# A change to a kernel

A Trainium2 kernel in raw Bass. Each change is traced through the code before it is run; then its result is given, and at the end why.

## The inputs

From the reference program:

~~~python
D_MODEL = 2048
BATCH = 1
SEQ = 512
DEPTH = 1
DEC_BATCH = 8
DEC_SEQ = 8
PAST_LEN = 4096
PAGE_SIZE = 128
A_HEAD = 64
A_WIDTH = D_MODEL // 2
A_HEADS = A_WIDTH // A_HEAD
A_DECAY_LORA = 64
A_ICL_LORA = 64
A_GATE_LORA = 160
A_GN_EPS = 64e-5
B_HEADS = 8
B_QK_HEAD = (D_MODEL // 2) // B_HEADS
B_V_HEAD = 2 * B_QK_HEAD
B_QK_WIDTH = B_HEADS * B_QK_HEAD
B_V_WIDTH = B_HEADS * B_V_HEAD
RET_CHUNK = 128
ROT_BASE = 10000.0
N_KEYS = 128
N_EXPERTS = N_KEYS * N_KEYS
PEER_HEADS = 8
PEER_QDIM = 256
PEER_TOPK = 16
PEER_BLOCK = 128
NORM_EPS = 1e-6
SHIFT_W = 3 * A_WIDTH + A_DECAY_LORA + A_ICL_LORA + A_GATE_LORA
A_SPLITS = [A_WIDTH, 2 * A_WIDTH, 3 * A_WIDTH, 3 * A_WIDTH + A_DECAY_LORA,
            3 * A_WIDTH + A_DECAY_LORA + A_ICL_LORA]
IN_SPLITS = [SHIFT_W, SHIFT_W + B_QK_WIDTH, SHIFT_W + 2 * B_QK_WIDTH,
             SHIFT_W + 2 * B_QK_WIDTH + B_V_WIDTH, SHIFT_W + 2 * B_QK_WIDTH + 2 * B_V_WIDTH]
IN_W = IN_SPLITS[-1] + 2 * D_MODEL
def setup_inputs(seed: int = 0) -> dict:
    key = jax.random.key(seed)
    ks = jax.random.split(key, 32)
    def nrm(k, shape, scale):
        return jax.random.normal(k, shape, F32) * scale
    L = DEPTH
    return {
        'x_prompt': nrm(ks[0], (BATCH, SEQ, D_MODEL), 1.0),
        'x_sample': nrm(ks[1], (DEC_BATCH, DEC_SEQ, D_MODEL), 1.0),
        'state_shift': nrm(ks[2], (L, DEC_BATCH, SHIFT_W), 1.0),
        'state_wkv': nrm(ks[3], (L, DEC_BATCH, A_HEADS, A_HEAD, A_HEAD), 0.3),
        'state_ret': nrm(ks[4], (L, DEC_BATCH, B_HEADS, B_QK_HEAD, B_V_HEAD), 0.3),
        'norm1': 1.0 + nrm(ks[5], (L, D_MODEL), 0.02),
        'w_in': nrm(ks[6], (L, D_MODEL, IN_W), D_MODEL ** -0.5),
        'mu_shift': jax.random.uniform(ks[7], (L, SHIFT_W), F32),
        'w0': jax.random.uniform(ks[8], (L, A_WIDTH), F32, -4.0, 1.0),
        'w_w2': nrm(ks[9], (L, A_DECAY_LORA, A_WIDTH), 0.1 * A_DECAY_LORA ** -0.5),
        'a0': nrm(ks[10], (L, A_WIDTH), 0.1),
        'w_a2': nrm(ks[11], (L, A_ICL_LORA, A_WIDTH), 0.1 * A_ICL_LORA ** -0.5),
        'w_g2': nrm(ks[12], (L, A_GATE_LORA, A_WIDTH), A_GATE_LORA ** -0.5),
        'k_k': 0.85 + nrm(ks[13], (L, A_WIDTH), 0.05),
        'k_a': 1.0 + nrm(ks[14], (L, A_WIDTH), 0.05),
        'r_k': nrm(ks[15], (L, A_WIDTH), 0.1),
        'lnx_w': 1.0 + nrm(ks[16], (L, A_WIDTH), 0.02),
        'lnx_b': nrm(ks[17], (L, A_WIDTH), 0.02),
        'w_pa': nrm(ks[18], (L, A_WIDTH, D_MODEL), A_WIDTH ** -0.5),
        'w_pb': nrm(ks[19], (L, B_V_WIDTH, D_MODEL), B_V_WIDTH ** -0.5),
        'w_out': nrm(ks[20], (L, D_MODEL, D_MODEL), D_MODEL ** -0.5),
        'norm2': 1.0 + nrm(ks[21], (L, D_MODEL), 0.02),
        'peer_wq': nrm(ks[22], (L, D_MODEL, PEER_HEADS * PEER_QDIM), D_MODEL ** -0.5),
        'peer_keys': nrm(ks[23], (L, PEER_HEADS, 2, N_KEYS, PEER_QDIM // 2), (PEER_QDIM // 2) ** -0.5),
        'peer_u': nrm(ks[24], (L, N_EXPERTS, D_MODEL), D_MODEL ** -0.5),
        'peer_v': nrm(ks[25], (L, N_EXPERTS, D_MODEL), PEER_HEADS ** -0.5),
        'norm_f': 1.0 + nrm(ks[26], (D_MODEL,), 0.02),
    }
def setup_inputs(seed=0):
    import zlib
    import numpy as np
    out = dict(_drawn_inputs(seed))
    spreads = {}
    factors = {'w_w2': 6.602, 'lnx_w': 10.471, 'lnx_b': 10.995, 'norm_f': 24.264, 'norm2': 9.109}
    for name, (base, spread) in spreads.items():
        noise = np.random.default_rng([zlib.crc32(name.encode()), seed]).standard_normal(out[name].shape)
        drawn = base * np.exp(spread * noise) if base else spread * noise
        out[name] = jnp.asarray(drawn.astype(out[name].dtype))
    for name, factor in factors.items():
        out[name] = (out[name] * factor).astype(out[name].dtype)
    return out
~~~

## The kernel

This version passes the check below. Parts that the changes do not touch are left out, as marked.

~~~python
from contextlib import ExitStack
import numpy as np
import concourse.bass as bass
from concourse import mybir
F32 = mybir.dt.float32
F32R = mybir.dt.float32r
U32 = mybir.dt.uint32
ALU = mybir.AluOpType
ACT = mybir.ActivationFunctionType
AX = mybir.AxisListType
P = 128
D = 2048
DC = D // P
TP = 512
NSEQ, LSEQ = 8, 8
TS = NSEQ * LSEQ
T = TP + TS
HT = T // 2
HEAD = 64
PAIRS = 8
C = 64
NCH = T // C
GRP = 3
PAST = 4096
PH = 8
NK = 128
TOPK = 16
NTT = -(-T // P)
LEAST = -3.0e38
TC = 48
LORA = 288
# ... lines 32 to 40 left out
class Steps:
    def __init__(self, sem, names):
        self.sem, self.names, self.n = sem, {x: k + 1 for k, x in enumerate(names)}, len(names)
# ... lines 44 to 50 left out
    def step(self, name):
        assert self.names[name] == self.told % self.n + 1, (name, self.told)
        self.told += 1
# ... lines 54 to 67 stand in the diff
    return ap.rearrange("p (a b) -> p a b", a=2)
def project(pe, out, weight, act, k=DC):
    for c in range(k):
        for h in range(2):
            last = pe.matmul(out[:, h, :], weight[:, c, :], act[:, c, h * HT:(h + 1) * HT],
                             start=(c == 0), stop=(c == k - 1))
    return last
def project3(pe, out, wh, wl, ah, al, k=DC):
# ... lines 76 to 86 left out
def low(dve, out, whole, high):
    return dve.tensor_tensor(out, whole, high.bitcast(F32), ALU.subtract)
def norm_stage(nc, K, tag, src, dst, gain, load=None, store=None, parts=None):
    with ExitStack() as ctx:
        ld = [ctx.enter_context(nc.semaphore(tag + f"_loaded{q}")) for q in range(4)]
        sq = ctx.enter_context(nc.semaphore(tag + "_squared"))
        ss = ctx.enter_context(nc.semaphore(tag + "_summed"))
        ms = ctx.enter_context(nc.semaphore(tag + "_mean"))
        rs = ctx.enter_context(nc.semaphore(tag + "_rstd"))
        dn = ctx.enter_context(nc.semaphore(tag + "_normed"))
        st = ctx.enter_context(nc.semaphore(tag + "_stored"))
        hi = ctx.enter_context(nc.semaphore(tag + "_high"))
# ... lines 99 to 143 left out
def inverse_plan():
    return [
# ... lines 146 to 158 left out
        ("Z", "J", "B", "Z", None, None),
    ]
def rwkv_stage(nc, K, a):
    with ExitStack() as ctx:
        def sb(name, shape):
# ... lines 164 to 172 stand in the diff
        par = sb("par", [P, PAIRS, 10])
        lmu = sb("lmu", [P, 3])
# ... lines 175 to 183 left out
        zx = sb("zx", [P, 3, 1 + TP + NSEQ * (LSEQ + 1)])
        dif = sb("dif", [P, T])
        rs, ks, vs = sb("rs", [P, T]), sb("ks", [P, T]), sb("vs", [P, T])
        lo0, lo1, lo2 = sb("lo0", [P, T]), sb("lo1", [P, T]), sb("lo2", [32, T])
        kk, ksq, cs, cse = sb("kk", [P, T]), sb("ksq", [P, T]), sb("cs", [P, T]), sb("cse", [P, T])
        sg, at, winc, gg = sb("sg", [P, T]), sb("at", [P, T]), sb("winc", [P, T]), sb("gg", [P, T])
        kf, bb, rk = sb("kf", [P, T]), sb("bb", [P, T]), sg
# ... lines 191 to 203 stand in the diff
        so = sb("so", [P, NSEQ, HEAD])
        gm, gv = sb("gm", [P, NCH]), sb("gv", [P, NCH])
        oo = sb("oo", [P, T])
# ... lines 207 to 212 stand in the diff
        plan = inverse_plan()
        by_vector = ("F2", "D2", "DT")
        products = [(n, g) for n in range(len(plan)) for g in range(len(groups))]
        def label(n, g):
            return f"{g}_{plan[n][0]}"
# ... lines 218 to 221 left out
        chain = [f"{x}{c}" for c in range(NCH - 1) for x in "RUSY"]
        pe_s = Steps(sem("tensor"), ["w", "a", "g", "ss", "bon"] + [f"x{c}" for c in range(NCH)] + inv + chain
                     + ["sR", "s8", "sY", "sU", "sV", "sS", "yT"])
        v_s = Steps(sem("vector"), ["sh_r", "sh_k", "ksq", "sh_v", "cse", "max", "rp", "b", "pq", "bv"]
# ... lines 226 to 228 left out
        a_s = Steps(sem("scalar"), ["sg", "at", "gg", "rkk", "exp"]
                    + [f"tv{c}" for c in range(NCH)] + to_act
                    + [f"Y{c}" for c in range(NCH - 1)] + ["rstd"])
        p_s = Steps(sem("pool"), ["kp"])
        made, copied, gate_out = sem("tile_made"), sem("tile_copied"), sem("gate_stored")
        rows_in, rows_out = Steps(sem("rows_in"), "rkv"), Steps(sem("rows_out"), "rkv")
        stream = Stream(PAIRS, "rkv")
# ... lines 236 to 261 stand in the diff
        padz = sem("zeroed")
        Z = [K.ps[:, 0:2, 0:HT], K.ps[:, 2:4, 0:HT]]
        X = [K.ps[:, 4 + b, :] for b in range(4)]
        W, A = K.ps[:, 4:6, 0:HT], K.ps[:, 6:8, 0:HT]
# ... lines 266 to 268 left out
        def evacuate(act, z, src, n=P):
            cur, _, scur, _ = views(z, n)
            act.copy(cur[:, 0:HT], src[0:n, 0, :])
            act.copy(cur[:, HT:TP], src[0:n, 1, 0:TP - HT])
            return act.copy(scur, src[0:n, 1, TP - HT:HT].rearrange("p (b l) -> p b l", b=NSEQ))
# ... lines 274 to 291 left out
            return pool.tensor_copy(s[:, :, 0], shin[0:n, t, :])
        CONSTS = 16 * (7 + 2 * 6)
# ... lines 294 to 300 stand in the diff
            for h, r in enumerate(ROWS2):
                own = slice(C * h, C * h + C)
                sp.dma_start(medge[r, 0, 1, :], a["c_moff"][r, own]).then_inc(consts, 16)
# ... lines 304 to 329 stand in the diff
                    low_weights(i + 1)
                for t in range(per):
                    n = stream.first[i] + t
                    if t == per - 1 and i < PAIRS - 1:
                        sp.wait_ge(v_s.sem, v_s.of(i, "sS"))
# ... lines 335 to 337 left out
                    if x == "g":
                        sp.wait_ge(copied, n + 1)
                        sp.dma_start(K.gate_raw[j], gbuf[:, :]).then_inc(gate_out, 16)
            sp.wait_ge(gate_out, 16 * stream.gates)
        @block.gpsimd
        def _(pool):
# ... lines 344 to 349 left out
            pool.drain().then_inc(padz, 1)
            pool.wait_ge(consts, CONSTS)
            for t, n in ((0, P), (1, P), (2, 32)):
                if t == 2:
                    pool.wait_ge(lsh, 1)
# ... lines 355 to 364 stand in the diff
                for t, x in enumerate("rkv"):
                    pool.wait_ge(v_s.sem, v_s.of(i, "sh_" + x, 1))
                    first_rows(pool, zx[:, t, :], 3 * i + t).then_inc(rows_in.step(x), 1)
                    pool.drain()
                for t, x in enumerate("rkv"):
                    pool.wait_ge(copied, number(x, i) + 1)
                    last_rows(pool, zx[:, t, :], 3 * i + t).then_inc(rows_out.step(x), 1)
                    pool.drain()
            pool.wait_ge(lsh, 3)
            rows(0)
            for i in range(PAIRS):
                pool.wait_ge(v_s.sem, v_s.of(i, "rp"))
                pool.wait_ge(a_s.sem, a_s.of(i, "exp"))
                pool.tensor_tensor(kf[:, :], kf[:, :], cs[:, :], ALU.mult).then_inc(p_s.step("kp"), 1)
# ... lines 379 to 403 stand in the diff
                    act.wait_ge(v_s.sem, v_s.of(j, "sh_" + x, 1))
                    act.wait_ge(rows_out.sem, rows_out.of(j, x, 1))
                    evacuate(act, zx[:, "rkv".index(x), :], Z[n % 2]).then_inc(copied, 1)
# ... lines 407 to 419 stand in the diff
                act.wait_ge(pe_s.sem, pe_s.of(i, "a"))
                act.activation(halves(at[:, :]), A, ACT.Sigmoid, bias=par[:, i, 4:5]).then_inc(a_s.step("at"), 1)
                act.wait_ge(pe_s.sem, pe_s.of(i, "g"))
                act.wait_ge(v_s.sem, v_s.of(i, "oa", 1))
                act.copy(halves(gg[:, :]), W).then_inc(a_s.step("gg"), 1)
# ... lines 425 to 431 left out
                act.activation(cs[:, :], cs[:, :], ACT.Exp, scale=DECAY).then_inc(a_s.step("exp"), 1)
# ... lines 433 to 455 left out
                act.activation(gv[:, :], gv[:, :], ACT.Exp, scale=-0.5).then_inc(a_s.step("rstd"), 1)
# ... lines 457 to 465 left out
            act.wait_ge(shst, 16)
            act.wait_ge(stored, 48 * PAIRS + 48)
# ... lines 468 to 496 stand in the diff
                for h in range(2):
                    tt = slice(h * HT, (h + 1) * HT)
                    last = pe.matmul(W[:, h, :], low2[0:64, 0:P], lo0[0:64, tt], start=True, stop=True)
                last.then_inc(pe_s.step("w"), 1)
            def both(out, lhs, rhs, start=True, stop=True):
# ... lines 502 to 508 stand in the diff
            for i in range(PAIRS):
                fill(i, "w")
                pe.wait_ge(v_s.sem, v_s.of(i, "oa", 1))
                for h in range(2):
                    tt = slice(h * HT, (h + 1) * HT)
# ... lines 514 to 516 left out
                pe.wait_ge(a_s.sem, a_s.of(i, "sg"))
# ... lines 518 to 615 left out
                pe.wait_ge(v_s.sem, v_s.of(i, "sU"))
                both(X[1][:, 0:HEAD], xm[:, c, 1, :], uu[:, :], stop=False)
                both(X[1][:, 0:HEAD], xm[:, c, 3, :], v, start=False).then_inc(pe_s.step("sV"), 1)
# ... lines 619 to 621 left out
                both(X[0], k, cse[:, 0:NSEQ * HEAD], start=False).then_inc(pe_s.step("sS"), 1)
                fill(i, "sS")
                pe.wait_ge(v_s.sem, v_s.of(i, "yn"))
                for c in range(NCH):
                    last = both(X[2 + c // 5][:, C * (c % 5):C * (c % 5) + C], yn[:, c, :], eye[:, :])
                last.then_inc(pe_s.step("yT"), 1)
                if i < PAIRS - 1:
                    decay_rows(i + 1)
# ... lines 630 to 638 stand in the diff
            dve.wait_ge(padz, 1)
            eye3 = eye[:, :].unsqueeze(1)
            for i in range(PAIRS):
                def shifted(x, slot, mu, out):
                    dve.wait_ge(copied, number(x, i) + 1)
                    dve.wait_ge(rows_in.sem, rows_in.of(i, x))
# ... lines 645 to 656 stand in the diff
                dve.tensor_tensor(cse[:, :], cs[:, :], sg[:, :], ALU.subtract).then_inc(v_s.step("cse"), 1)
                dve.drain()
                dve.wait_ge(pe_s.sem, pe_s.of(i, "ss"))
                dve.tensor_scalar(halves(rk[:, :]), A, 1e-24, None, ALU.max).then_inc(v_s.step("max"), 1)
                dve.drain()
                dve.wait_ge(a_s.sem, a_s.of(i, "at"))
# ... lines 663 to 678 left out
                dve.tensor_tensor(pq[:, :, 1, :], by_chunk(rs), by_chunk(winc), ALU.mult).then_inc(v_s.step("pq"), 1)
                dve.wait_ge(pe_s.sem, pe_s.of(i, "bon"))
                dve.tensor_tensor(halves(ksq[:, :]), W, halves(vs[:, :]), ALU.mult).then_inc(v_s.step("bv"), 1)
                dve.drain()
                for c in range(NCH):
                    kind = c // (NCH - 1)
                    x = X[c % 2][:, 0:5 * C].rearrange("p (a b) -> p a b", a=5)
                    dve.wait_ge(pe_s.sem, pe_s.of(i, f"x{c}"))
                    dve.tensor_tensor(edge[:, c, :, :], x[:, 0:2, :], medge[:, kind, :, :], ALU.mult)
# ... lines 688 to 694 stand in the diff
                    name, _, _, to, plus, minus = plan[n]
                    s = slice(GRP * g, GRP * g + GRP)
                    src = X[j % 4][:, 0:GRP * C].rearrange("p (a b) -> p a b", a=GRP)
# ... lines 698 to 707 left out
                    elif name in by_vector:
                        dve.wait_ge(pe_s.sem, pe_s.of(i, label(n, g)))
                        dve.tensor_copy(mats[to][:, s, :], src).then_inc(v_s.step(label(n, g)), 1)
                dve.drain()
                dve.wait_ge(stored, 48 * i + 48)
                for c in range(NCH - 1):
# ... lines 714 to 719 left out
                    dve.wait_ge(pe_s.sem, pe_s.of(i, f"S{c}"))
                    end = C * c + C - 1
# ... lines 722 to 727 stand in the diff
                    dve.drain()
                    return dve.tensor_reduce(out, big[:, :, :].rearrange("p b v -> p v b"), AX.X, ALU.add)
# ... lines 730 to 733 left out
                dve.scalar_tensor_tensor(out=rn[:, :], in0=X[1][:, 0:HEAD], scalar=-1.0, in1=r1,
                                         op0=ALU.mult, op1=ALU.subtract).then_inc(v_s.step("s8"), 1)
                dve.drain()
                dve.wait_ge(pe_s.sem, pe_s.of(i, "sY"))
                own_rows(X[2], y1).then_inc(v_s.step("sY"), 1)
                dve.drain()
                dve.wait_ge(pe_s.sem, pe_s.of(i, "sU"))
                dve.tensor_copy(uu[:, :], X[3][:, 0:HEAD]).then_inc(v_s.step("sU"), 1)
# ... lines 742 to 746 left out
                dve.wait_ge(pe_s.sem, pe_s.of(i, "sV"))
                dve.tensor_tensor(yy[:, NCH - 1, :], X[1][:, 0:HEAD], y1, ALU.add).then_inc(v_s.step("sV"), 1)
# ... lines 749 to 762 left out
                dve.tensor_scalar(gv[:, :], gv[:, :], 1.0 / HEAD, GN_EPS, ALU.mult, ALU.add).then_inc(v_s.step("var"), 1)
                dve.wait_ge(pe_s.sem, pe_s.of(i, "sS"))
                last_w = winc[:, TP + LSEQ - 1:T:LSEQ].unsqueeze(2).broadcast_to([P, NSEQ, HEAD])
                dve.tensor_tensor(so[:, :, :], X[0].rearrange("p (b v) -> p b v", b=NSEQ), s0[:, :, :], ALU.add)
                dve.drain()
# ... lines 768 to 774 stand in the diff
                for b, lo, hi in ((0, 0, 5 * C), (1, 5 * C, T)):
                    dve.tensor_scalar(kk[:, lo:hi], X[2 + b][:, 0:hi - lo], par[:, i, 8:9], par[:, i, 9:10],
                                      ALU.mult, ALU.add)
                dve.drain()
                dve.tensor_tensor(kk[:, :], kk[:, :], ksq[:, :], ALU.add)
                dve.drain()
                dve.tensor_tensor(oo[:, :], kk[:, :], gg[:, :], ALU.mult).then_inc(v_s.step("oa"), 1)
                dve.drain()
# ... lines 783 to 788 stand in the diff
        def sem(name):
            return ctx.enter_context(nc.semaphore("ret_" + name))
        TILES = ["q", "k", "v0", "v1", "g0", "g1"]
        FILL = 4
        NT = NRC + 1
        raw = sb("w", [P, 2, DC, P])
        wh, wl = sb("wh", [P, 2, DC, P], F32R), sb("wl", [P, 2, DC, P], F32R)
# ... lines 796 to 814 left out
        tiles = [(x, 0) for x in TILES[:4]]
# ... lines 816 to 828 left out
        starts, ends, total = {}, {}, 0
# ... lines 830 to 834 left out
        def ended(i, x):
            return [4 + len(TILES) * i + t for t in ends[x]]
        pe_s = Steps(sem("tensor"), ["swq", "swk", "t0", "t1", "t2"]
                     + [f"s{c}" for c in range(NT)] + [x for c in range(NRC) for x in (f"o{c}", f"R{c}")]
                     + [f"o{NRC}"] + [f"RS{p}" for p in range(4)] + ["ss"])
        v_s = Steps(sem("vector"), ["q", "k"] + [f"s{c}" for c in range(NT)]
# ... lines 841 to 847 stand in the diff
        Z = [K.ps[:, 2 * n:2 * n + 2, 0:HT] for n in range(2)]
        X = [K.ps[:, 4 + b, :] for b in range(4)]
        XX = [K.ps[:, 4 + 2 * b:6 + 2 * b, 0:HT] for b in range(2)]
        def chunk(c):
            return slice(RC * c, RC * c + (RC if c < NRC else TS))
        block = ctx.enter_context(nc.Block())
        @block.sync
        def _(sp):
            def load(n):
                if n < len(tiles):
                    x, j = tiles[n]
                    if x == "G":
                        src = a["w_ga"][j] if j < DC else a["w_gb"][j - DC]
                    else:
                        src = a["w_ret"][j, TILES.index(x)]
                    if n >= 2:
                        sp.wait_ge(split_l, n - 1)
                    sp.dma_start(raw[:, n % 2, :, :], src).then_inc(w_in[n % 2], 16)
# ... lines 866 to 882 left out
            for i in range(HB):
                for t in range(len(TILES)):
# ... lines 885 to 890 left out
                    if tiles[n][0] == "G":
                        sp.wait_ge(copied, n + 1)
                        sp.dma_start(K.gate_raw[tiles[n][1]], gbuf[:, :]).then_inc(gate_out, 16)
            sp.wait_ge(gate_out, 16 * FILL)
        @block.tensor
        def _(pe):
            pe_s.ahead(pe)
            def pieces(lo, hi):
                for m in range(lo, hi):
                    n, c = m // DC, m % DC
                    z, w, v = Z[n % 2], wh[:, n % 2, c, :], wl[:, n % 2, c, :]
                    if c == 0:
# ... lines 903 to 910 stand in the diff
                        pe.matmul(z[:, h, :], w, K.low[:, c, t], start=False, stop=False)
                    for h in range(2):
                        t = slice(h * HT, (h + 1) * HT)
                        last = pe.matmul(z[:, h, :], v, K.high[:, c, t], start=False, stop=(c == DC - 1))
                    if c == DC - 1:
                        last.then_inc(made, 1)
# ... lines 917 to 994 left out
        def _(act):
# ... lines 996 to 1003 left out
            def tile_out(n):
# ... lines 1005 to 1016 left out
                elif x in ("g0", "g1"):
                    act.wait_ge(v_s.sem, v_s.of(j, "ob", 1))
                    last = act.activation(halves(gate[:, int(x[1]), :]), z, ACT.Silu)
                else:
                    act.wait_ge(gate_out, 16 * (j - K.gates_made + FILL))
# ... lines 1022 to 1029 stand in the diff
                part(n + 2)
            def head(i):
                def finished(x):
# ... lines 1033 to 1067 left out
        def _(dve):
            v_s.ahead(dve)
            def part(n):
                if n < len(tiles):
# ... lines 1072 to 1080 stand in the diff
            def head(i):
                own = head_constants(i)
# ... lines 1083 to 1134 left out
                dve.wait_ge(pe_s.sem, pe_s.of(i, "ss"))
# ... lines 1136 to 1147 left out
def merge_a_stage(nc, K, a, m):
    with ExitStack() as ctx:
        def sb(name, shape, dt=F32):
            return ctx.enter_context(nc.sbuf_tensor("ma_" + name, shape, dt))
        def sem(name):
            return ctx.enter_context(nc.semaphore("ma_" + name))
# ... lines 1154 to 1159 left out
        before = {x: [sum(y == x for y, _ in units[:u]) for u in range(len(units) + 1)] for x in "gp"}
        K.gb_raw = K.gate_raw[DC:2 * DC]
        oh, oa = sb("oa_high", [P, PAIRS, T], F32R), sb("oa", [P, PAIRS, T])
        ol = overlaid(nc, "ma_oa_low", [P, PAIRS, T])
        raw, high, lows = (sb(n, [P, 2, DC, P], dt) for n, dt in (("w", F32), ("high", F32R), ("low", F32R)))
        ga, gb = sb("ga", [P, 2, T]), sb("gb", [P, 2, T])
        Z = [K.ps[:, 2 * n:2 * n + 2, 0:HT] for n in range(4)]
        w_in, ga_in = [sem("w_in0"), sem("w_in1")], [sem("ga_in0"), sem("ga_in1")]
        oa_in, oa_high, oa_split = sem("oa_in"), sem("oa_high"), sem("oa_split")
        split_h, split_l, made = sem("weights_high"), sem("weights_low"), sem("made")
        opened, merged, copied, stored = sem("gate_opened"), sem("merged"), sem("gate_copied"), sem("gate_stored")
        block = ctx.enter_context(nc.Block())
        @block.sync
        def _(sp):
            def load(u):
                x, j = units[u]
                if x == "p":
                    src = a["w_pa"][j]
                else:
                    src = a["w_ga"][j] if j < DC else a["w_gb"][j - DC]
                if u >= 2:
                    sp.wait_ge(split_l, u - 1)
                sp.dma_start(raw[:, u % 2, 0:deep[x], :], src).then_inc(w_in[u % 2], 16)
# ... lines 1183 to 1260 left out
class Pairs:
    def __init__(self, nc, ctx, tag, a_names, v_names):
        def sb(name, dt=F32):
            return ctx.enter_context(nc.sbuf_tensor(tag + name, [P, 2, DC, P], dt))
        def sem(name):
            return ctx.enter_context(nc.semaphore(tag + name))
        self.raw, self.high, self.low = sb("w"), sb("w_high", F32R), sb("w_low", F32R)
        self.pe_s = Steps(sem("tensor"), ["0", "1"])
        self.a_s, self.v_s = Steps(sem("scalar"), a_names), Steps(sem("vector"), v_names)
        self.wt, self.first = [sem("w_in0"), sem("w_in1")], sem("first_parts")
# ... lines 1271 to 1275 left out
def merge_b_stage(nc, K, a, m, m_low, oh, m_high):
    with ExitStack() as ctx:
        def sem(name):
            return ctx.enter_context(nc.semaphore("mb_" + name))
# ... lines 1280 to 1282 left out
        W = Pairs(nc, ctx, "mb_", ["s0", "h0", "r0", "s1", "h1", "r1"], ["m0", "l0", "r0", "m1", "l1", "r1"])
        pe_s, a_s, v_s = W.pe_s, W.a_s, W.v_s
        gates, loaded = [sem("gate_in0"), sem("gate_in1")], [sem(f"ob_in{q}") for q in range(4)]
        Z = [K.ps[:, 2 * u:2 * u + 2, 0:HT] for u in range(2)]
# ... lines 1287 to 1334 left out
        def _(dve):
# ... lines 1336 to 1344 left out
            def body(i, last):
                for u in range(2):
                    total = m[:, 2 * i + u, :]
# ... lines 1348 to 1361 left out
def out_stage(nc, K, a, m_high, m_low, x1):
    K.x1_sb = x1
    with ExitStack() as ctx:
        W = Pairs(nc, ctx, "out_", ["h0", "h1"], ["0", "l0", "1", "l1"])
        pe_s, a_s, v_s = W.pe_s, W.a_s, W.v_s
        loaded = ctx.enter_context(nc.semaphore("out_x_in"))
        Z = [K.ps[:, 2 * u:2 * u + 2, 0:HT] for u in range(2)]
# ... lines 1369 to 1418 left out
def route_stage(nc, K, a, top_v, top_i):
    with ExitStack() as ctx:
        def sb(name, shape, dt=F32):
            return ctx.enter_context(nc.sbuf_tensor("rt_" + name, shape, dt))
        def sem(name):
            return ctx.enter_context(nc.semaphore("rt_" + name))
        w = sb("w", [P, DC, P])
        wh, wl = sb("wh", [P, 2, DC, P], F32R), sb("wl", [P, 2, DC, P], F32R)
# ... lines 1427 to 1434 left out
        wt, loaded, zeroed, first = sem("w"), sem("keys_in"), sem("zeroed"), sem("first_parts")
        saved = sem("x1_saved")
        K.x1 = nc.dram_tensor("x1_kept", (P, DC, T), F32, kind="Internal").ap()
        K.h = nc.dram_tensor("h_kept", (ROWS, P, T), F32, kind="Internal").ap()
# ... lines 1439 to 1536 left out
    K.top = top_v, top_i
def gates_stage(nc, K, a, slots):
# ... lines 1539 to 1543 left out
    with ExitStack() as ctx:
        def sem(name):
            return ctx.enter_context(nc.semaphore("ah_" + name))
        def sb(name, shape, dt=F32):
            return ctx.enter_context(nc.sbuf_tensor("ah_" + name, shape, dt))
# ... lines 1549 to 1554 left out
        total = sb("total", [P, PH])
# ... lines 1556 to 1575 left out
        Z = [K.ps[:, 2 * n:2 * n + 2, 0:HT] for n in range(2)]
# ... lines 1577 to 1757 left out
def experts_stage(nc, K, a, x1):
    R, HD, W = 4, DC // 2, 512
    HALVES = 2 * ROWS // R
    FULL = TP // P
    with ExitStack() as ctx:
        def sb(name, shape, dt=F32):
            return ctx.enter_context(nc.sbuf_tensor("va_" + name, shape, dt))
        def sem(name):
            return ctx.enter_context(nc.semaphore("va_" + name))
# ... lines 1767 to 1780 left out
        made, added, x_in, s_in = sem("made"), sem("added"), sem("x1_in"), sem("sel_in")
        zeroed, turned, summed = sem("zeroed"), sem("turned"), sem("summed")
        OUTS_HALF = 2 * NTT
        Z = [K.ps[:, n, :] for n in range(8)]
# ... lines 1785 to 1832 left out
        def _(pe):
            pe.sem_inc(made, OUTS_HALF)
            def half(i, k, left):
# ... lines 1836 to 1840 left out
                for o, bank, m, w in outputs(k):
                    pe.wait_ge(added, OUTS_HALF * n + o + 1)
                    for j in range(R):
                        high, lows = (vh[:, k % 2, j, W * w:W * w + W], vl[:, k % 2, j, W * w:W * w + W])
# ... lines 1845 to 2021 left out
def build(nc, a):
    K = Kit()
    with ExitStack() as ctx:
        K.ps = ctx.enter_context(nc.psum_tensor("ps", [P, 8, 512], F32))
        K.ones = ctx.enter_context(nc.sbuf_tensor("ones", [P, P], F32))
        K.ident = ctx.enter_context(nc.sbuf_tensor("ident", [P, P], F32))
        K.half30 = ctx.enter_context(nc.sbuf_tensor("half30", [P, 1], F32))
        K.hn = ctx.enter_context(nc.sbuf_tensor("hn", [P, DC, T], F32))
        K.low, m_high, K.hh = (overlaid(nc, n, [P, DC, T]) for n in ("hn_low", "m_high", "hn2_high"))
        K.oa = nc.dram_tensor("oa", (PAIRS, P, T), F32, kind="Internal").ap()
        K.ob = nc.dram_tensor("ob", (HB, P, 2, T), F32, kind="Internal").ap()
# ... lines 2033 to 2045 left out
        with nc.sbuf_tensor("x1a", [P, DC, T], F32) as xt:
# ... lines 2047 to 2049 left out
        K.high, ob_high = (overlaid(nc, n, [P, DC, T]) for n in ("hn_high", "ob_high"))
        K.gb = nc.dram_tensor("gb", (DC, P, T), F32, kind="Internal").ap()
        ret_stage(nc, K, a)
        g2 = ctx.enter_context(nc.sbuf_tensor("g2", [P, 2, DC], F32))
        with nc.sbuf_tensor("m", [P, DC, T], F32) as m:
# ... lines 2055 to 2065 left out
        K.gates = nc.dram_tensor("gates", (P, T // TC, ROWS, TC), F32, kind="Internal").ap()
        with nc.sbuf_tensor("hn2_low", [P, DC, T], F32R) as K.hl:
            with nc.sbuf_tensor("hn2", [P, DC, T], F32) as hn2:
                norm_stage(nc, K, "n2", x1, hn2, g2[:, 0, :], parts=(K.hh, K.hl))
            with nc.sbuf_tensor("slots", [P, 3, NTT * P], F32) as slots:
                with (nc.sbuf_tensor("top_v", [P, NTT, 2 * PH, TOPK], F32) as top_v,
                      nc.sbuf_tensor("top_i", [P, NTT, 2 * PH, TOPK], F32) as top_i):
# ... lines 2073 to 2076 left out
        with nc.sbuf_tensor("y_sb", [P, DC, T], F32) as y:
            norm_stage(nc, K, "nf", x1, y, g2[:, 1, :], store=a["y"])
def kernel(**inputs):
# ... lines 2080 to 2084 left out
    a.update({n: nc.dram_tensor(n, s, F32, kind="ExternalOutput").ap() for n, s in OUTS.items()})
# ... lines 2086 to 2089 left out
    rkv = sh[:, :3 * PAIRS].reshape(P, PAIRS, 3, 1 + NSEQ).transpose(3, 2, 1, 0).reshape(1 + NSEQ, 3 * PAIRS * P)
# ... lines 2091 to 2097 left out
~~~

## The check

Each version is built for the chip and then run in the instruction-level simulator with its race detector on. The run must end, and the outputs must be finite and agree with the reference within bounds. A version can fail by a data race, a semaphore race, a deadlock, NaN or inf, wrong values, a read of memory that it has not written, or a refusal by the build. The simulator fills memory that was never written with NaN and refuses most reads of bytes that still belong to an earlier tile.

## Change 1, to the kernel above

~~~diff
--- before.py
+++ after.py
@@ -54,14 +54,14 @@
         return self.sem
 class Stream:
     def __init__(self, pairs, per_pair):
-        self.tiles = [(x, 0) for x in "rkv"]
+        self.tiles = [("l", n) for n in range(3)] + [(x, 0) for x in "rkv"]
         gate = 0
         for i in range(pairs):
             for x in (per_pair if i < pairs - 1 else "g" * len(per_pair)):
                 self.tiles.append((x, gate if x == "g" else i + 1))
                 gate += x == "g"
         self.gates = gate
-        self.first = [3 + len(per_pair) * i for i in range(pairs + 1)]
+        self.first = [6 + len(per_pair) * i for i in range(pairs + 1)]
     def number(self, x, i):
         return self.tiles.index((x, i))
 def halves(ap):
@@ -164,9 +164,10 @@
             return ctx.enter_context(nc.sbuf_tensor("rwkv_" + name, shape, F32))
         def sem(name):
             return ctx.enter_context(nc.semaphore("rwkv_" + name))
-        ring = sb("weights", [P, 3, DC, P])
-        lora_w = ring[:, :, :, :].rearrange("p a b c -> p (a b c)")[:, 0:DC * LORA]\
-            .rearrange("p (c n) -> p c n", c=DC)
+        K.hn_high = ctx.enter_context(nc.sbuf_tensor("rwkv_hn_high", [P, DC, T], F32R))
+        K.hn_high_at = nc.sbuf_base - 4 * DC * T
+        raw = sb("w", [P, DC, P])
+        wh, wl = (ctx.enter_context(nc.sbuf_tensor("rwkv_" + n, [P, 2, DC, P], F32R)) for n in ("wh", "wl"))
         low2 = sb("low2", [P, 2 * P])
         low3 = sb("low3", [32, P])
         s0 = sb("s0", [P, NSEQ, HEAD])
@@ -191,13 +192,10 @@
         pq = sb("pq", [P, NCH, 2, C])
         xm = sb("xm", [P, NCH, 4, C])
         edge = sb("edge", [P, NCH, 2, C])
-        ilow = sb("ilow", [P, NCH, C])
         tok = sb("tok", [P, NCH, 3, C])
-        zz = sb("zz", [P, NCH, C])
-        mats = {x: sb("m" + x, [P, NCH, C]) for x in "ABEGHJL"}
         st = sb("st", [P, 2, HEAD])
         rn, uu = sb("rn", [P, HEAD]), sb("uu", [P, HEAD])
-        yy, yn = sb("yy", [P, NCH, HEAD]), sb("yn", [P, NCH, HEAD])
+        yy = sb("yy", [P, NCH, HEAD])
         big = um = cs[:, 0:NSEQ * HEAD].rearrange("p (b v) -> p b v", b=NSEQ)
         vm = cse[:, 0:NSEQ * HEAD].rearrange("p (b v) -> p b v", b=NSEQ)
         r1, y1 = kk[:, 0:HEAD], kk[:, HEAD:2 * HEAD]
@@ -207,6 +205,8 @@
         ROWS2 = [slice(HEAD * h, HEAD * h + HEAD) for h in range(2)]
         def by_chunk(x):
             return x[:, :].rearrange("p (c t) -> p c t", c=NCH)
+        ilow, zz, yn = by_chunk(kf), by_chunk(bb), by_chunk(vs)
+        mats = {x: by_chunk(y) for x, y in zip("ABEGHJL", (rs, ks, kk, at, sg, cs, cse))}
         def part(x, c):
             return x[:, C * c:C * c + C]
         groups = [range(g * GRP, (g + 1) * GRP) for g in range(NCH // GRP)]
@@ -236,26 +236,23 @@
         tiles, number, per = stream.tiles, stream.number, 3
         K.gates_made = stream.gates
         K.gate_raw = nc.dram_tensor("gate_raw", (2 * DC, P, T), F32, kind="Internal").ap()
-        after = {"w": 5, "a": 3, "g": 3, "ss": 10, "bon": 13, "x": 2, "sY": 3, "sU": 3, "sV": 1, "sS": 15}
-        after.update({x[0]: 1 for x in plan})
-        after.update({x: 1 for x in chain if x[0] != "Y"})
+        after = {"w": 2, "a": 2, "g": 2, "ss": 5, "bon": 7, "x": 1, "f4": 1, "e2": 1, "sY": 1, "sU": 2, "sS": 8}
+        after.update({x: 1 for x in chain if x[0] in "RU"})
         points = ["w", "a", "g", "ss", "bon", "x"] + [x[0] for x in plan] + chain + ["sY", "sU", "sV", "sS"]
         ends, starts, total = {}, {}, 0
         for x in points:
             starts[x] = total
             total += after.get(x, 0)
-            ends[x] = [m // 32 for m in range(starts[x], total) if m % 32 == 31]
-        assert total == 32 * per, total
-        assert ends["sS"] == [per - 1]
+            ends[x] = [m // DC for m in range(starts[x], total) if m % DC == DC - 1]
+        assert total == DC * per, total
+        assert ends["bon"] == [0] and ends["U5"] + ends["R5"] == [1] and ends["sS"] == [2]
         consts = sem("consts")
-        lw = sem("lora_weights")
-        wt = [sem(f"tile_in{n}") for n in range(3)]
+        w_in, split_h, split_l = sem("tile_in"), sem("tile_high"), [sem("tile_low0"), sem("tile_low1")]
+        hn_h, hn_l = sem("hn_high"), sem("hn_low")
         small, state_in = sem("small_weights"), sem("state_in")
         stored = sem("stored")
         shst = sem("shift_stored")
-        lz = sem("lora_projected")
         lin = sem("lora_shift_in")
-        lev = sem("lora_evacuated")
         lsh = sem("lora_shifted")
         ldn = sem("lora_done")
         lout = sem("lora_shift_out")
@@ -294,7 +291,21 @@
         block = ctx.enter_context(nc.Block())
         @block.sync
         def _(sp):
-            sp.dma_start(lora_w, a["w_lora"]).then_inc(lw, 16)
+            def load(n):
+                if n < len(tiles):
+                    x, j = tiles[n]
+                    if n:
+                        sp.wait_ge(split_l[(n - 1) % 2], (n - 1) // 2 + 1)
+                    if x == "l":
+                        m = min(LORA - P * j, P)
+                        sp.dma_start(raw[:, :, 0:m], a["w_lora"][:, :, P * j:P * j + m]).then_inc(w_in, 16)
+                    else:
+                        if x == "g":
+                            src = a["w_ga"][j] if j < DC else a["w_gb"][j - DC]
+                        else:
+                            src = a["w_rkv"][j, "rkv".index(x)]
+                        sp.dma_start(raw[:, :, :], src).then_inc(w_in, 16)
+            load(0)
             for dst, src in ((par, "w_par"), (lmu, "lora_mu"), (shin, "shift_in"), (one0, "c_one0"),
                              (mseq, "c_mseq"), (blk, "c_blk"), (eye, "c_sel")):
                 sp.dma_start(dst[:], a[src]).then_inc(consts, 16)
@@ -304,26 +315,15 @@
                 sp.dma_start(medge[r, :, 0, :], a["c_mlow"][r, :, own]).then_inc(consts, 16)
                 for n, src in enumerate((0, 2, 1, 3)):
                     sp.dma_start(mask[r, :, n, :], a["c_mask"][r, :, src, own]).then_inc(consts, 16)
-            def load(n):
-                if n < len(tiles):
-                    x, j = tiles[n]
-                    if n >= 3:
-                        sp.wait_ge(made, n - 2)
-                    if x == "g":
-                        src = a["w_ga"][j] if j < DC else a["w_gb"][j - DC]
-                    else:
-                        src = a["w_rkv"][j, "rkv".index(x)]
-                    sp.dma_start(ring[:, n % 3, :, :], src).then_inc(wt[n % 3], 16)
             def low_weights(i):
                 sp.dma_start(low2[:, :], a["w_low2"][i]).then_inc(small, 16)
                 sp.dma_start(low3[:, :], a["w_low3"][i]).then_inc(small, 16)
-            sp.wait_ge(lz, 3)
-            for n in range(3):
+            for n in range(1, 4):
                 load(n)
             low_weights(0)
             sp.dma_start(s0[:, :, :], a["wkv_in"][0]).then_inc(state_in, 16)
-            for n in range(3):
-                load(n + 3)
+            for n in range(4, 9):
+                load(n)
             for i in range(PAIRS):
                 if i < PAIRS - 1:
                     sp.wait_ge(pe_s.sem, pe_s.of(i, "g"))
@@ -355,10 +355,10 @@
                 first_rows(pool, zx[:, t % 2, :], PAIRS * 3 + t, n).then_inc(lin, 1)
                 pool.drain()
                 if t == 1:
-                    pool.wait_ge(lev, 1)
+                    pool.wait_ge(copied, 1)
                     last_rows(pool, zx[:, 0, :], PAIRS * 3, P).then_inc(lout, 1)
             for t, n in ((1, P), (2, 32)):
-                pool.wait_ge(lev, t + 1)
+                pool.wait_ge(copied, t + 1)
                 last_rows(pool, zx[:, t % 2, :], PAIRS * 3 + t, n).then_inc(lout, 1)
                 pool.drain()
             def rows(i):
@@ -379,25 +379,33 @@
                 pool.drain()
                 if i < PAIRS - 1:
                     rows(i + 1)
+                    n = stream.first[i] + 4
+                    pool.wait_ge(split_h, n + 1)
+                    pool.tensor_tensor(wl[:, n % 2, :, :], raw[:, :, :], wh[:, n % 2, :, :].bitcast(F32), ALU.subtract)\
+                        .then_inc(split_l[n % 2], 1)
         @block.scalar
         def _(act):
             a_s.ahead(act)
             act.sem_inc(stored, 48)
-            for t, n in ((0, P), (1, P), (2, 32)):
-                act.wait_ge(lz, t + 1)
-                act.wait_ge(padz, 1)
-                if t == 2:
-                    act.wait_ge(lsh, 1)
-                    act.wait_ge(lout, 1)
-                evacuate(act, zx[:, t % 2, :], Z[t % 2], n).then_inc(lev, 1)
-            act.wait_ge(lsh, 3)
-            act.activation(lo0[0:64, :], lo0[0:64, :], ACT.Tanh)
-            act.activation(lo1[:, :], lo1[:, :], ACT.Sigmoid)
-            act.activation(lo2[:, :], lo2[:, :], ACT.Sigmoid).then_inc(ldn, 1)
+            def high(n):
+                if n < len(tiles):
+                    x, j = tiles[n]
+                    m = min(LORA - P * j, P) if x == "l" else P
+                    if n >= 2:
+                        act.wait_ge(made, n - 1)
+                    act.wait_ge(w_in, 16 * n + 16)
+                    act.copy(wh[:, n % 2, :, 0:m], raw[:, :, 0:m]).then_inc(split_h, 1)
             def copy_out(n):
                 x, j = tiles[n]
                 act.wait_ge(made, n + 1)
-                if x == "g":
+                if x == "l":
+                    act.wait_ge(padz, 1)
+                    if j == 2:
+                        act.wait_ge(lsh, 1)
+                        act.wait_ge(lout, 1)
+                    m = min(LORA - P * j, P)
+                    evacuate(act, zx[:, j % 2, :], Z[n % 2], m).then_inc(copied, 1)
+                elif x == "g":
                     act.wait_ge(gate_out, 16 * j)
                     act.copy(halves(gbuf[:, :]), Z[n % 2]).then_inc(copied, 1)
                 else:
@@ -407,13 +415,26 @@
             def finished(i, names):
                 for x in names:
                     for t in ends[x]:
+                        high(stream.first[i] + t + 2)
                         copy_out(stream.first[i] + t)
             def decay_gate(i):
                 act.wait_ge(pe_s.sem, pe_s.of(i, "w"))
                 act.wait_ge(v_s.sem, v_s.of(i, "b", 1))
                 act.activation(halves(sg[:, :]), W, ACT.Sigmoid, bias=par[:, i, 3:4]).then_inc(a_s.step("sg"), 1)
+            high(0)
+            for c in range(DC):
+                act.copy(K.hn_high[:, c, :], K.hn[:, c, :]).then_inc(hn_h, 1)
+            high(1)
+            for n in range(3):
+                high(n + 2)
+                copy_out(n)
+            act.wait_ge(lsh, 3)
+            act.activation(lo0[0:64, :], lo0[0:64, :], ACT.Tanh)
+            act.activation(lo1[:, :], lo1[:, :], ACT.Sigmoid)
+            act.activation(lo2[:, :], lo2[:, :], ACT.Sigmoid).then_inc(ldn, 1)
             act.wait_ge(lout, 3)
-            for n in range(3):
+            for n in range(3, 6):
+                high(n + 2)
                 copy_out(n)
             decay_gate(0)
             for i in range(PAIRS):
@@ -468,29 +489,29 @@
         @block.tensor
         def _(pe):
             pe_s.ahead(pe)
-            pe.wait_ge(lw, 16)
-            for t, n in ((0, P), (1, P), (2, 32)):
-                if t == 2:
-                    pe.wait_ge(lev, 1)
-                for c in range(DC):
-                    for h in range(2):
-                        last = pe.matmul(Z[t % 2][0:n, h, :], lora_w[:, c, P * t:P * t + n],
-                                         K.hn[:, c, h * HT:(h + 1) * HT], start=(c == 0), stop=(c == DC - 1))
-                last.then_inc(lz, 1)
-            pe.wait_ge(lev, 3)
             def project_pieces(lo, hi):
-                for m in range(lo, hi):
-                    n, c, h = m // 32, m % 32 // 2, m % 2
-                    if m % 32 == 0:
-                        pe.wait_ge(wt[n % 3], 16 * (n // 3) + 16)
+                for q in range(lo, hi):
+                    n, c = q // DC, q % DC
+                    x, j = tiles[n]
+                    m = min(LORA - P * j, P) if x == "l" else P
+                    z, w, v = Z[n % 2][0:m], wh[:, n % 2, c, 0:m], wl[:, n % 2, c, 0:m]
+                    if c == 0:
+                        pe.wait_ge(split_l[n % 2], n // 2 + 1)
                         if n >= 2:
                             pe.wait_ge(copied, n - 1)
-                    last = pe.matmul(Z[n % 2][:, h, :], ring[:, n % 3, c, :], K.hn[:, c, h * HT:(h + 1) * HT],
-                                     start=(c == 0), stop=(c == DC - 1))
-                    if m % 32 == 31:
+                    if n == 0:
+                        pe.wait_ge(hn_l, c + 1)
+                    for h in range(2):
+                        t = slice(h * HT, (h + 1) * HT)
+                        pe.matmul(z[:, h, :], w, K.hn_high[:, c, t], start=(c == 0), stop=False)
+                        pe.matmul(z[:, h, :], w, K.low[:, c, t], start=False, stop=False)
+                    for h in range(2):
+                        t = slice(h * HT, (h + 1) * HT)
+                        last = pe.matmul(z[:, h, :], v, K.hn_high[:, c, t], start=False, stop=(c == DC - 1))
+                    if c == DC - 1:
                         last.then_inc(made, 1)
             def fill(i, x):
-                m = 32 * stream.first[i] + starts[x]
+                m = DC * stream.first[i] + starts[x]
                 project_pieces(m, m + after.get(x, 0))
             def decay_rows(i):
                 pe.wait_ge(small, 32 * i + 32)
@@ -502,7 +523,7 @@
                 for r in ROWS2:
                     last = pe.matmul(out[r], lhs[r], rhs[r], start=start, stop=stop)
                 return last
-            project_pieces(0, 96)
+            project_pieces(0, 6 * DC)
             pe.wait_ge(ldn, 1)
             pe.wait_ge(consts, CONSTS)
             decay_rows(0)
@@ -630,9 +651,25 @@
         @block.vector
         def _(dve):
             v_s.ahead(dve)
+            def lows(n, quarters=range(4)):
+                if n < len(tiles):
+                    x, j = tiles[n]
+                    m = min(LORA - P * j, P) if x == "l" else P
+                    if 0 in quarters:
+                        dve.wait_ge(split_h, n + 1)
+                    k = slice(4 * quarters[0], 4 * quarters[-1] + 4)
+                    last = low(dve, wl[:, n % 2, k, 0:m], raw[:, k, 0:m], wh[:, n % 2, k, 0:m])
+                    if 3 in quarters:
+                        last.then_inc(split_l[n % 2], 1)
+            lows(0)
+            for c in range(DC):
+                dve.wait_ge(hn_h, c + 1)
+                low(dve, K.low[:, c, :], K.hn[:, c, :], K.hn_high[:, c, :]).then_inc(hn_l, 1)
+            lows(1)
             dve.wait_ge(consts, CONSTS)
             for t, (n, out) in enumerate(((P, lo0), (P, lo1), (32, lo2))):
-                dve.wait_ge(lev, t + 1)
+                lows(t + 2)
+                dve.wait_ge(copied, t + 1)
                 dve.wait_ge(lin, t + 1)
                 shift(dve, zx[:, t % 2, :], lmu[0:n, t:t + 1], out, n).then_inc(lsh, 1)
                 dve.drain()
@@ -645,12 +682,18 @@
                     shift(dve, zx[:, slot, :], par[:, i, mu:mu + 1], out).then_inc(v_s.step("sh_" + x), 1)
                     dve.drain()
                 shifted("r", 0, 0, rs)
+                if i == 0:
+                    lows(5)
                 shifted("k", 1, 1, ks)
                 dve.tensor_scalar(kk[:, :], ks[:, :], par[:, i, 5:6], None, ALU.mult)
                 dve.drain()
                 dve.tensor_tensor(ksq[:, :], kk[:, :], kk[:, :], ALU.mult).then_inc(v_s.step("ksq"), 1)
                 dve.drain()
+                if i == 0:
+                    lows(6)
                 shifted("v", 2, 2, vs)
+                if i == 0:
+                    lows(7)
                 dve.wait_ge(a_s.sem, a_s.of(i, "sg"))
                 dve.tensor_tensor_scan(cs[:, :], one0[:, :], sg[:, :], 0.0, ALU.mult, ALU.add)
                 dve.drain()
@@ -688,7 +731,7 @@
                     dve.tensor_tensor(xm[:, c, :, :], x[:, 1:5, :], mask[:, kind, :, :], ALU.mult)\
                         .then_inc(v_s.step(f"mx{c}"), 1)
                 dve.drain()
-                dve.scalar_tensor_tensor(out=ilow[:, :, :], in0=edge[:, :, 0, :], scalar=-1.0,
+                dve.scalar_tensor_tensor(out=ilow, in0=edge[:, :, 0, :], scalar=-1.0,
                                          in1=eye3.broadcast_to([P, NCH, C]), op0=ALU.mult, op1=ALU.add)\
                     .then_inc(v_s.step("il"), 1)
                 for j, (n, g) in enumerate(products):
@@ -722,6 +765,10 @@
                     dve.tensor_scalar(st[:, (c + 1) % 2, :], X[3][:, 0:HEAD], winc[:, end:end + 1], None, ALU.mult)\
                         .then_inc(v_s.step(f"S{c}"), 1)
                     dve.drain()
+                    if c < 4:
+                        lows(stream.first[i] + 2, (c,))
+                    elif c >= 6:
+                        lows(stream.first[i] + 3, range(2 * c - 12, 2 * c - 10))
                 seq = mseq[:, :].unsqueeze(2).broadcast_to([P, NSEQ, HEAD])
                 def own_rows(bank, out):
                     dve.tensor_tensor(big[:, :, :], bank.rearrange("p (b v) -> p b v", b=NSEQ), seq, ALU.mult)
@@ -768,7 +815,7 @@
                 dve.tensor_tensor(so[:, :, :], so[:, :, :], last_w, ALU.mult).then_inc(v_s.step("sS"), 1)
                 dve.drain()
                 dve.wait_ge(a_s.sem, a_s.of(i, "rstd"))
-                dve.tensor_tensor(yn[:, :, :], yy[:, :, :], gv[:, :].unsqueeze(2).broadcast_to([P, NCH, HEAD]), ALU.mult)\
+                dve.tensor_tensor(yn, yy[:, :, :], gv[:, :].unsqueeze(2).broadcast_to([P, NCH, HEAD]), ALU.mult)\
                     .then_inc(v_s.step("yn"), 1)
                 dve.drain()
                 dve.wait_ge(pe_s.sem, pe_s.of(i, "yT"))
@@ -783,6 +830,7 @@
 def ret_stage(nc, K, a):
     K.x1_at = nc.sbuf_base - 4 * DC * T
     K.hn_at = K.low.manual_sbuf_range[0]
+    assert K.hn_high_at == K.x1_at
     with ExitStack() as ctx:
         def sb(name, shape, dt=F32):
             return ctx.enter_context(nc.sbuf_tensor("ret_" + name, shape, dt))
@@ -841,7 +889,6 @@
                     + [f"R{c}" for c in range(NRC)] + [f"RS{p}" for p in range(4)] + ["ms", "ob"])
         a_s = Steps(sem("scalar"), ["vt0", "vt1", "vt2"] + [f"o{c}" for c in range(NT)] + ["sq", "rstd"])
         w_in = [sem("w_in0"), sem("w_in1")]
-        hn_h, hn_l = sem("hn_high"), sem("hn_low")
         made, split_h, split_l, copied = sem("tile_made"), sem("weights_high"), sem("weights_low"), sem("tile_copied")
         cons, consts, r0s, stored = [sem("head_consts0"), sem("head_consts1")], sem("consts"), sem("state_in"), sem("stored")
         gate_out = sem("gate_stored")
@@ -903,8 +950,6 @@
                         pe.wait_ge(split_l, n + 1)
                         if n >= 2:
                             pe.wait_ge(copied, n - 1)
-                    if n == 0:
-                        pe.wait_ge(hn_l, c + 1)
                     for h in range(2):
                         t = slice(h * HT, (h + 1) * HT)
                         pe.matmul(z[:, h, :], w, K.high[:, c, t], start=(c == 0), stop=False)
@@ -1022,8 +1067,6 @@
                     last = act.copy(halves(gbuf[:, :]), z)
                 last.then_inc(copied, 1)
             part(0)
-            for c in range(DC):
-                act.copy(K.high[:, c, :], K.hn[:, c, :]).then_inc(hn_h, 1)
             part(1)
             for n in range(4):
                 tile_out(n)
@@ -1072,9 +1115,6 @@
                     dve.wait_ge(split_h, n + 1)
                     low(dve, wl[:, n % 2, :, :], raw[:, n % 2, :, :], wh[:, n % 2, :, :]).then_inc(split_l, 1)
             part(0)
-            for c in range(DC):
-                dve.wait_ge(hn_h, c + 1)
-                low(dve, K.low[:, c, :], K.hn[:, c, :], K.high[:, c, :]).then_inc(hn_l, 1)
             for n in range(1, 6):
                 part(n)
             dve.wait_ge(consts, 48)
~~~

### Trace

1. Hunks in order.
- `Stream`: three "l" tiles in front, `first` = 6+3i, 30 tiles.
- Buffers: `ring` gives way to `hn_high`, a single `raw`, and two-slot `wh`/`wl` (F32R).
- `ilow`, `zz`, `yn`, `mats` become views of `kf`, `bb`, `vs` and `rs, ks, kk, at, sg, cs, cse`.
- `after`/`ends` counted in 16 pieces per tile; new semaphores `w_in`, `split_h`, `split_l[2]`, `hn_h`, `hn_l`.
- SP: `load` waits on `split_l`; prologue loads 0..8.
- Pool: `lev` becomes `copied`; new subtract into `wl`.
- ACT: `high(n)`, "l" branch of `copy_out`, `hn_high` copies.
- PE: three matmuls per half, waits on `split_l`, `hn_l`.
- DVE: `lows`, `K.low` split, `ilow`/`yn` syntax.
- `ret_stage`: assert added, `hn` split and its waits removed.

2. Piece count. Named entries: 2+2+2+5+7+1+1+1+1+2+8 = 32; R and U for c = 0..7 give 16; total 48, provided "f4" and "e2" are plan names (plan left out). w, a, g, ss cover 0..10, bon 11..17, which holds 15: `ends["bon"] == [0]`. x 18, f4 and e2 take 19, 20, Rc = 21+2c, so R5 = 31 ends tile 1. U7 = 36, sY 37, sU 38..39, sS 40..47. Both asserts hold.

3. SBUF. Added per partition: `hn_high` 36,864, `raw` 8,192, `wh`+`wl` 32,768 = 77,824. Removed: `ring` 24,576 and ten tiles of 9×64×4 = 2,304, total 47,616. Net +30,208 B. Lines 175-183 are left out, so the total cannot be formed.

4. Assert `K.hn_high_at == K.x1_at`. `hn_high` is the first allocation of `rwkv_stage`, so `hn_high_at` equals the base at stage entry; `x1_at` is the base at `ret_stage` entry minus 36,864. Equality needs an allocation of that size between them, where the `x1a` block sits; lines 2033-2049 decide it and are left out.

5. Moved read. `ret_stage` matmuls read `K.high[:, c, t]`. `K.high` is created in `build` as `overlaid(nc, "hn_high", ...)`, and its only printed writer, `act.copy(K.high[:, c, :], K.hn[:, c, :])`, is removed. The bytes are now written only as `rwkv_hn_high`, a tensor released when `rwkv_stage` exits. Who writes them under the name `K.high` before the first read? No printed line. The check refuses most reads of bytes that belong to an earlier tile. The body of `overlaid` is left out, so any exemption for manual ranges is unseen. `K.low` differs: it is written and read under one handle created before both stages. On the printed lines this read is refused, on every schedule, at the first matmul of `ret_stage`. An earlier fault in `rwkv_stage` would come before it.

6. Prologue liveness. ACT: `high(0)`, 16 copies, `high(1)`, then `high(2)` waits `made >= 1` and `w_in >= 48`. `load(2)` waits `split_l[1] >= 1` from `lows(1)`, issued by DVE before the `consts` wait. `lows(2)` waits `split_h >= 3`, met by `high(2)`. `high(3)` needs `made >= 2` and `load(3)` (`split_l[0] >= 2`, from `lows(2)`). `high(4)` needs `made >= 3`: tile 2 needs `lows(2)` and `copied >= 1`, both given. `load(4)` needs `lows(3)`, which follows shift t=0 (`copied 1`, `lin 1`). `copy_out(2)` waits `lsh 1`, `lout 1`, both given. `lows(4)` precedes shift t=2. No cycle so far.

7. Tiles 3..7. After `lsh 3`, ACT runs `high(5)` (`made 4`, `load(5)` after `lows(4)`), `copy_out(3)`; DVE `shifted("r")`, `lows(5)`. `high(6)` needs `made 5` and `load(6)` after `lows(5)`; `copy_out(4)` follows, then `shifted("k")`, `lows(6)`. `high(7)` needs `made 6` (tile 5 after `lows(5)`), then `copy_out(5)`, `shifted("v")`, `lows(7)`. `load(8)` waits on `lows(7)`, which needs no DMA issued after it. Order holds.

8. Semaphore values. `w_in` is shared by every weight load, yet `load(n)` waits for the low part of n-1, which follows `high(n-1)`, which waited `w_in >= 16n`: one load in flight, so 16n+16 is met only by load n. In the consts block `load(0)` uses its own semaphore. `split_l[1]` increments come from tiles 1, 3, 5, 7, 9 (DVE), 11 (DVE), and so on, chained through `split_h`. For i=0 pool takes n = 10, slot 0, sixth increment; PE waits 10//2+1 = 6. Counts agree.

9. Steady state, i=0. `high(8)` follows the end of tile 6 (bon); DVE `lows(8)` in quarters at c = 0..3; PE first needs tile 8 at piece 32 (U5): met. `high(9)` follows R5 and needs `load(9)`, after quarter 3; DVE `lows(9)` at c=6 covers range(0,2), k = 0..8, and c=7 range(2,4), k = 8..16. `high(10)` at sS, then pool's low; PE needs tile 10 at the next pair's piece 16. Placement of the `finished` calls and of the loop's `load` argument is left out. Last trip i=7: `first` = 27, `lows(29)` runs, `lows(30)` and `high(30)`, `high(31)` are skipped, pool skips at i=7. Every tile 0..29 has one low.

10. Slot reuse. `wh[n%2]` and `wl[n%2]` are rewritten after `made >= n-1`, directly for `high`, through `split_h` for the lows. `raw` is overwritten after the last low instruction's increment; earlier quarters sit behind `dve.drain()` calls, and all four wait once on `split_h` at quarter 0. Closed by those waits.

11. Tile 2 has m = 288−256 = 32: DMA, `high`, `lows` and matmuls all slice `0:m`, so no unwritten column is read. PSUM: `start` on h=0 and h=1 hits separate banks, 288 columns each.

12. Pool's subtract writes an F32R output from SBUF operands; no PSUM is involved. On GpSimd F32R output the Trainium skill does not say. Its neighbour is `rows(i + 1)`, ending in `pool.drain()`, on other buffers.

13. Aliases. `ilow` over `kf`: pool's `kp` writes `kf`; `ilow` is written after the `x{c}` waits and a drain. `yn` over `vs`: `bv` read `vs` earlier on DVE; the next `shifted("v")` follows DVE's `yT` wait. `mats["H"]` is `sg`: `decay_gate(i+1)` writes `sg` after PE's "w" of the next pair, issued after `yT`, by which DVE's copies and PE's chain reads have been waited on. `mats["G"]` is `at`, rewritten after PE "a". Lines 518-615 holding PE's `mats` reads are left out; no printed pair is unordered.

14. Weighing. No deadlock or semaphore fault shows in `rwkv_stage`. Space, the assert and the F32R pool output are possible build refusals resting on unseen lines; alias races are possible but unshown. The read of `K.high` with no writer under its name is independent of schedule. The forecast is a refused read at the first `ret_stage` matmul.

Verdict before the run: it reads memory that it has not written, or goes out of bounds (chance of passing: 36 in 100).

### Result

The version read memory that it had not written, or went out of bounds.

~~~text
RuntimeError: Attempt to read data for sbuf tensor hn_high_12292 (id: 65) accessed memory that's potentially conflicting with
  - rwkv_hn_high (line 167, 
~~~

## Trying a fix

Step 5 found it: `hn_high_12292` (id 65) is the `K.high` handle, and its bytes were written as `rwkv_hn_high`, line 167; the message is cut there. One handle must serve writer and readers. Placing it with `overlaid` likely matches `K.low`, which already crosses both stages.

~~~diff
--- before.py
+++ after.py
@@ -165,6 +165,7 @@
         def sem(name):
             return ctx.enter_context(nc.semaphore("rwkv_" + name))
-        K.hn_high = ctx.enter_context(nc.sbuf_tensor("rwkv_hn_high", [P, DC, T], F32R))
+        ctx.enter_context(nc.sbuf_tensor("rwkv_hn_high", [P, DC, T], F32R))
         K.hn_high_at = nc.sbuf_base - 4 * DC * T
+        K.high = K.hn_high = overlaid(nc, "hn_high", [P, DC, T])
         raw = sb("w", [P, DC, P])
         wh, wl = (ctx.enter_context(nc.sbuf_tensor("rwkv_" + n, [P, 2, DC, P], F32R)) for n in ("wh", "wl"))
@@ -2088,5 +2089,5 @@
         rwkv_stage(nc, K, a)
         x1 = ctx.enter_context(nc.sbuf_tensor("x1", [P, DC, T], F32))
-        K.high, ob_high = (overlaid(nc, n, [P, DC, T]) for n in ("hn_high", "ob_high"))
+        ob_high = overlaid(nc, "ob_high", [P, DC, T])
         K.gb = nc.dram_tensor("gb", (DC, P, T), F32, kind="Internal").ap()
         ret_stage(nc, K, a)
~~~

ScalarE then writes `hn_high` and both stages read that same handle, while the assert keeps its address. The new use rests on `overlaid` placing a tensor over the latest allocation; its body is left out, but the collision at the asserted address supports this. The SBUF total is unchanged and no semaphore count moves. An alias race, or wrong values in later stages that the refusal hid, could still show. A pass is more likely than not. Chance of passing: 77 in 100.

The patched version passed the check.

The pass confirms that one `overlaid` handle for writer and readers satisfies the check. The patch moves no instruction and likely no address, so it only quiets the check while the program does the same as before; the patched version was not run on a chip. It gives up no overlap and no part of the change. The try guessed at the left-out body of `overlaid`; the pass fits that guess but does not print the address.

## Why change 1 failed

The rule comes from the check: most reads through one tensor of bytes that still belong to another are refused, this one among them, even where both handles give the same address. Before the change, the copy in `ret_stage` wrote through `K.high`, and `pe.wait_ge(hn_l, c + 1)` ordered the reads behind it.

Likely only the checker objects: the same bytes would be read on a chip, provided nothing overwrites them between the stages, which rests on left-out lines.

The trace in hindsight. Step 5 decided it and holds, though the cut message does not name the reading instruction. Step 4 was wrong on one point: it put the allocation between the stages where the `x1a` block sits, while the context lines of the patch show that it is `x1`, allocated right after `rwkv_stage(nc, K, a)`. Steps 2, 4, 9 and 13 rested on left-out lines, and step 5 on the unseen body of `overlaid`, which gave no exemption. The build was accepted, which settles the space doubt of step 3, the two asserts of step 2, the assert of step 4 and, for the builder, the F32R pool output of step 12. The patched version keeps those asserts, the pool output and the aliases of step 13, so the aliases raise no race in the simulator; that says nothing of the chip. The trace named no second fault, and the patched version showed none.

To carry over. When a change moves the writer of an SBUF buffer into an earlier stage under a new tensor and leaves the readers on an overlaid handle, check that the readers use the handle that did the writing. An assert that the addresses match does not satisfy the simulator's rule on bytes that belong to an earlier tile.
